# A change to a kernel

A Trainium2 kernel in Tile. Each change is traced through the code before it is run; then its result is given, and at the end why.

## The inputs

From the reference program:

~~~python
D_MODEL = 1024
BATCH = 1
SEQ = 256
DEPTH = 2
HGRN_WIDTH = D_MODEL // 2
HGRN_HEAD_DIM = 128
HGRN_HEADS = HGRN_WIDTH // HGRN_HEAD_DIM
HGRN_CHUNK = 64
HGRN_PROJ = 4 * HGRN_WIDTH
RWKV_WIDTH = D_MODEL // 2
RWKV_HEAD_DIM = 64
RWKV_HEADS = RWKV_WIDTH // RWKV_HEAD_DIM
RWKV_DECAY_LORA = 64
RWKV_AAA_LORA = 64
RWKV_GATE_LORA = 128
RWKV_LN_EPS = 64e-5
RWKV_PROJ = 3 * RWKV_WIDTH + RWKV_DECAY_LORA + RWKV_AAA_LORA + RWKV_GATE_LORA
AR_PROJ = HGRN_PROJ + RWKV_PROJ
ATTN_HEADS = 8
ATTN_HEAD_DIM = D_MODEL // ATTN_HEADS
MOBA_BLOCK = 256
MOBA_TOPK = 3
MOBA_QCHUNK = 64
ROPE_THETA = 10000.0
D_FF = 4 * D_MODEL
PLE_DIM = 256
N_EVEN = (DEPTH + 1) // 2
N_ODD = DEPTH // 2
NORM_EPS = 1e-6
DEPTH_2 = 1
CHUNK = 64
D_MIX = D_MODEL
C_CONV = D_MIX // 4
CONV_WIDTH = 31
N_HEADS = 8
HEAD_DIM = 64
D_ATT = N_HEADS * HEAD_DIM
D_Q_LAT = 256
D_KV_LAT = 128
IDX_HEADS = 8
IDX_DIM = 64
TOPK_MAX = 256
Q_BLOCK = 128
C_POOL = D_MIX // 4
POOL_WINDOWS = (2, 4, 8, 16)
N_GROUPS = 4
def setup_inputs(seed=0):
    out = dict(first_inputs(seed))
    for name, value in second_inputs(seed + 1).items():
        if name != "x":
            out[name + "_2"] = value
    return out
def setup_inputs(seed=0):
    import zlib
    import numpy as np
    out = dict(_drawn_inputs(seed))
    spreads = {}
    factors = {'hgrn_lb': 3.672,
     'hgrn_onorm': 2.802,
     'rwkv_w2': 8.0,
     'rwkv_a2': 3.958,
     'rwkv_kk': 8.0,
     'rwkv_ka': 2.883,
     'rwkv_ln_w': 3.048,
     'rwkv_ln_b': 6.899,
     'q_norm': 8.0,
     'k_norm': 8.0,
     'norm1_g_2': 8.0,
     'conv_b_2': 8.0,
     'conv_ln_g_2': 8.0,
     'conv_ln_b_2': 8.0,
     'q_norm_g_2': 8.0,
     'kv_norm_g_2': 8.0,
     'w_uq_2': 3.973,
     'w_uk_2': 3.839,
     'pool_scale_2': 7.923,
     'norm2_g_2': 6.173,
     'router_g_b_2': 8.0,
     'router_e_b_2': 8.0}
    for name, (base, spread) in spreads.items():
        noise = np.random.default_rng([zlib.crc32(name.encode()), seed]).standard_normal(out[name].shape)
        drawn = base * np.exp(spread * noise) if base else spread * noise
        out[name] = jnp.asarray(drawn.astype(out[name].dtype))
    for name, factor in factors.items():
        out[name] = (out[name] * factor).astype(out[name].dtype)
    return out
~~~

## The kernel

This version passes the check below. Parts that the changes do not touch are left out, as marked.

~~~python
from contextlib import ExitStack
import numpy as np
import concourse.bass as bass
import concourse.tile as tile
from concourse import mybir
from concourse._compat import with_exitstack
F32 = mybir.dt.float32
F32R = mybir.dt.float32r
U8 = mybir.dt.uint8
BF16 = mybir.dt.bfloat16
I32 = mybir.dt.int32
AF = mybir.ActivationFunctionType
ALU = mybir.AluOpType
AX = mybir.AxisListType
PSUM = bass.MemoryType.PSUM
S = 256
D = 1024
KT = 8
# ... lines 19 to 22 left out
def _layout_cols():
    o = 0
    for name, n in (("attn_norm0", 8), ("attn_norm1", 8), ("mlp_norm0", 8), ("mlp_norm1", 8), ("mu", 14),
                    ("w0", 4), ("a0", 4), ("k_k", 4), ("k_a", 4), ("r_k", 4), ("lb", 12), ("norm1_g", 8),
# ... lines 27 to 33 left out
def tile_body(ctx, tc, a, out, stop=None, dbg=None):
    nc = tc.nc
    V, A, G, T = nc.vector, nc.scalar, nc.gpsimd, nc.tensor
    mult, add, sub, amax = ALU.mult, ALU.add, ALU.subtract, ALU.max
    const = ctx.enter_context(tc.tile_pool(name="const", bufs=1))
    keep = ctx.enter_context(tc.tile_pool(name="keep", bufs=1))
    wpool = []
    wsp = []
    w0 = ctx.enter_context(tc.tile_pool(name="w0", bufs=1))
    pa = ctx.enter_context(tc.tile_pool(name="pa", bufs=4, space=PSUM))
# ... lines 44 to 46 left out
    def psb():
        return ppool[0].tile([128, 512], F32, name="pb")
    def psf():
        return ppool[1].tile([128, 512], F32, name="pf")
    def dump(name, ap):
        if dbg is not None and name in dbg:
            nc.sync.dma_start(dbg[name], ap)
    x = keep.tile([128, 2, D], F32, name="x")
    for tb in range(2):
# ... lines 56 to 67 left out
    def row_bcast(pool, name, src, n):
        t = pool.tile([128, n], F32, name=name)
        nc.scalar.dma_start(t, src.partition_broadcast(128))
        return t
    def slab(src, k, n):
        t = wpool[-1].tile([128, k, n], F32, name="w", tag="w", padded_shape=[128, 2048 // n, n])
        nc.sync.dma_start(t, src.rearrange("(k p) n -> p k n", p=128))
        return t
    def split_tile(src, k, n):
        t = wsp[-1].tile([128, 2, k, n], F32R, name="s", tag="s", padded_shape=[128, 2, 1024 // n, n])
        hi, lo = t[:, 0], t[:, 1]
        A.copy(hi, src)
        V.tensor_tensor(lo, src, hi, sub)
        return hi, lo
    def split_rows(src, k, n):
        t = slab(src, k, n)
# ... lines 84 to 89 left out
    def split_cols(src, n):
        t = slab(src, KT, n)
        return [split_tile(t[:, :, c:c + 128], KT, 128) for c in range(0, n, 128)]
# ... lines 93 to 96 left out
    def split(dst, i, src, scale=None, bias=None):
        if scale is None:
            A.copy(dst[0], src)
            V.tensor_tensor(dst[1], src, dst[0], sub)
        else:
            A.activation(dst[0], src, AF.Copy, scale=scale)
            V.scalar_tensor_tensor(dst[1], src, scale, dst[0], op0=mult, op1=sub)
    def pair(name):
        return (w0.tile([128, KT, S], F32R, name=name + "h"), w0.tile([128, KT, S], F32R, name=name + "l"))
    def rsqrt_small(outap, inap, scale, eps):
        n = inap.shape[-1]
        G.tensor_scalar(outap, inap, scale, eps, op0=mult, op1=add)
        G.tensor_tensor(outap, outap, mhalf[:, :n], ALU.pow)
    def token_rstd(name):
        ss = w0.tile([128, 2], F32, name="ss", bufs=2)
        rs = keep.tile([128, 2], F32, name=name)
        for tb in range(2):
            junk = w0.tile([128, D], BF16, name="junk")
            A.activation(junk, x[:, tb, :], AF.Square, accum_out=ss[:, tb:tb + 1])
        rsqrt_small(rs, ss, 1.0 / D, EPS)
        return rs, ss
    def transpose_tokens(src, dst, kts, evac):
        for k0 in range(0, len(kts), 2):
            p = psb()
            for i, kt in enumerate(kts[k0:k0 + 2]):
                for tb in range(2):
                    T.transpose(p[:, i * 256 + tb * 128:i * 256 + tb * 128 + 128], src(tb, kt), ident)
            for i, kt in enumerate(kts[k0:k0 + 2]):
                evac(kt, p[:, i * 256:(i + 1) * 256])
    def alt(i):
        return A if i % 2 else V
    def scaled(i, dst, src, s):
        if i % 2:
            A.activation(dst, src, AF.Copy, scale=s)
        else:
            V.tensor_scalar(dst, src, s, None, op0=mult)
    def plain(i, dst, src):
        if i % 2:
            A.copy(dst, src)
        else:
            V.tensor_copy(dst, src)
    def x_to_features(gain):
        xT = pair("xT")
        def ev(kt, p):
            split((xT[0][:, kt, :], xT[1][:, kt, :]), kt, p, None if gain is None else gain[:, kt:kt + 1])
        transpose_tokens(lambda tb, kt: x[:, tb, kt * 128:(kt + 1) * 128], xT, list(range(KT)), ev)
# ... lines 143 to 149 left out
    def dense_tok(act, nkt, src, ncol, consume):
        for n0 in range(0, ncol, 1024):
# ... lines 152 to 154 left out
            for k0 in range(0, nkt, ks):
                w = split_rows(src[k0 * 128:(k0 + ks) * 128, n0:n0 + nn], ks, nn)
# ... lines 157 to 169 left out
    def dense_tok1(act, nkt, src, consume):
        acc = [psa(), psa()]
        for k0 in range(0, nkt, 4):
            w = slab(src[k0 * 128:(k0 + 4) * 128, :], 4, 512)
# ... lines 174 to 177 left out
        for tb in range(2):
# ... lines 179 to 182 left out
    def mixer0(aT):
        es = ctx.enter_context(ExitStack())
        wpool.append(es.enter_context(tc.tile_pool(name="wp0", bufs=3)))
        ppool.append(es.enter_context(tc.tile_pool(name="pb0", bufs=4, space=PSUM)))
        R = es.enter_context(tc.tile_pool(name="R0", bufs=1))
        RW = es.enter_context(tc.tile_pool(name="R0w", bufs=2))
        def r4(shape, name):
            return R.tile(shape, F32, name=name, tag="r4", bufs=17)
        def h4(shape, name):
            return R.tile(shape, F32, name=name, tag="h4", bufs=8)
        cst = R.tile([128, 642], F32, name="c0")
        nc.scalar.dma_start(cst, a["c0"])
        maskE, maskL, scan0, hind = (cst[:, 0:256], cst[:, 256:384], cst[:, 384:640], cst[:, 640:642])
        lvl = R.tile([128, 15 * 128], U8, name="lvl")
        lvf = wpool[-1].tile([128, 15 * 128], F32, name="lvf", tag="w")
        nc.scalar.dma_start(lvf, a["lvl"])
        V.tensor_copy(lvl, lvf)
        ones64 = R.tile([128, 128], F32, name="ones64")
# ... lines 201 to 205 left out
        g2w = R.tile([128, 512], F32, name="g2w")
        nc.scalar.dma_start(g2w, a["rwkv_g2"])
        rows = row_bcast(R, "rows0", a["rows0"], 1536)
        onorm, ln_w, ln_b = rows[:, 0:512], rows[:, 512:1024], rows[:, 1024:1536]
        omu = R.tile([128, 14], F32, name="omu")
        V.tensor_scalar(omu, col("mu", 0, 14), -1.0, 1.0, op0=mult, op1=add)
        hw0 = R.tile([128, 8], F32, name="hw0")
        V.tensor_scalar(hw0, col("w0", 0, 8), 0.5, None, op0=mult)
        ka2 = R.tile([128, 8], F32, name="ka2")
        V.tensor_scalar(ka2[:, 0:4], col("k_a", 0, 4), 0.5, None, op0=mult)
        V.tensor_scalar(ka2[:, 4:8], col("k_a", 0, 4), -0.5, 1.0, op0=mult, op1=add)
        rkind = R.tile([128, 4, 2], F32, name="rkind")
# ... lines 218 to 221 left out
        lt = R.tile([128, 4, 8], F32, name="lt")
# ... lines 223 to 228 left out
        rs, _ = token_rstd("rs0")
        xn = [r4([128, D], f"xn{tb}") for tb in range(2)]
        for tb in range(2):
            V.tensor_scalar(xn[tb], x[:, tb, :], rs[:, tb:tb + 1], None, op0=mult)
        hT = w0.tile([128, KT, S], F32, name="hT0", tag="xTh")
        transpose_tokens(lambda tb, kt: xn[tb][:, kt * 128:(kt + 1) * 128], hT, list(range(KT)),
                         lambda kt, p: scaled(kt, hT[:, kt, :], p, col("attn_norm0", kt)))
        def proj(c0, use, ps):
            w = slab(a["w_in_ar"][:, c0:c0 + 256], KT, 256)
            for i in range(2):
                p = ps()[:, 0:256]
                mm_feat(p, w, hT, KT, i * 128)
                use(i, p)
        def shifted(dst, p, t):
            e = RW.tile([128, S + 1], F32, name="ext")
# ... lines 244 to 246 left out
        wa = R.tile([128, S], F32, name="wa")
        gd = R.tile([128, S], F32, name="gd")
# ... lines 249 to 267 left out
        for j2 in range(2):
            sq = RW.tile([128, 2, S], F32, name="sq", tag="t2", bufs=4)
# ... lines 270 to 284 left out
        V.tensor_scalar(ta, ta, 0.5, 0.5, op0=mult, op1=add)
# ... lines 286 to 290 left out
        tot = R.tile([128, 8, 2], F32, name="tot")
# ... lines 292 to 298 left out
        pc = R.tile([128, 4], F32, name="pc")
# ... lines 300 to 305 left out
        for m in range(2):
            for h in range(2):
# ... lines 308 to 312 left out
                bd.append(t)
# ... lines 314 to 316 left out
        rh = r4([128, 4, S], "rh")
        V.tensor_tensor(rh, rx, eL, mult)
        V.tensor_tensor(rx, rx, kp, mult)
        bon = R.tile([128, 2, 8], F32, name="bon")
# ... lines 321 to 327 left out
        for m in range(2):
            f = RW.tile([128, 4, 128], F32, name="bkf", tag="t2", bufs=4)
# ... lines 330 to 341 left out
        for b in range(2):
# ... lines 343 to 354 left out
            for j in range(4):
                js = slice(2 * j, 2 * j + 2)
                for m in range(2):
                    p = psb()
                    for h in range(2):
                        for q, r in enumerate((al, rh)):
# ... lines 361 to 370 left out
        for l in range(1, 7):
            for b in range(2):
                for hh in range(2):
                    hs = slice(4 * hh, 4 * hh + 4)
                    Wm = RW.tile([128, 4, 128], F32, name="Wm", bufs=3)
# ... lines 376 to 408 left out
        Sbd = R.tile([128, 4, 128], F32, name="Sbd")
        G.memset(Sbd[0:64, :, 64:128], 0.0)
        G.memset(Sbd[64:128, :, 0:64], 0.0)
        for b in range(2):
            bs = slice(b * 128, b * 128 + 128)
            X = RW.tile([128, 512], F32, name="X", tag="t2", bufs=4)
            SA = RW.tile([128, 512], F32, name="SA", tag="t2", bufs=4)
# ... lines 416 to 441 left out
            for j in range(4):
                if b:
                    T.matmul(py[:, j * 128:(j + 1) * 128], rh[:, j, bs], Sbd[:, j, :], start=True, stop=False,
# ... lines 445 to 450 left out
            st = RW.tile([128, 8, 4], F32, name="st")
            y = RW.tile([128, 512], F32, name="y", tag="t2", bufs=4)
            y2 = RW.tile([128, 512], F32, name="y2", tag="t2", bufs=4)
# ... lines 454 to 485 left out
        for j2 in range(2):
            def useq(i, p):
                th = RW.tile([128, S], F32, name="th")
                A.activation(th, p, AF.Tanh, scale=0.5)
                V.scalar_tensor_tensor(q[:, 2 * j2 + i, :], th, 1.0, p, op0=add, op1=mult)
# ... lines 491 to 495 left out
        def useg(tb, h, p):
            th = RW.tile([128, 512], F32, name="thg", tag="t2", bufs=4)
            A.activation(th, p, AF.Tanh, scale=0.5)
            V.scalar_tensor_tensor(hg[:, tb, :], th, 1.0, p, op0=add, op1=mult)
            G.tensor_tensor(hg[:, tb, :], hg[:, tb, :], onorm, mult)
        dense_tok1(hT, KT, a["w_in_ar"][:, 1024:1536], usev)
        dense_tok1(hT, KT, a["w_in_ar"][:, 1536:2048], useg)
        ST = h4([128, 2, 4, 128], "ST")
        STx = R.tile([128, 4, 128], F32, name="STx")
# ... lines 505 to 551 left out
        for b in range(2):
# ... lines 553 to 558 left out
            st = RW.tile([128, 4, 2], F32, name="hst")
            o = RW.tile([128, 512], F32, name="ho", tag="t2", bufs=4)
# ... lines 561 to 572 left out
        es.close()
    def ffn(l):
        rs, _ = token_rstd(f"rsf{l}")
        rs2 = keep.tile([128, 2], F32, name=f"rsf2{l}")
        G.tensor_tensor(rs2, rs, rs, mult)
# ... lines 578 to 580 left out
        def up(j):
# ... lines 582 to 585 left out
            mm_feat3(p, wu.pop(j), xT, KT)
            r = work.tile([128, S], F32, name="relu")
            A.activation(r, p, AF.Relu)
            u = work.tile([128, S], F32, name="u")
            uh = work.tile([128, S], F32R, name="uh", bufs=3)
            ul = work.tile([128, S], F32R, name="ul", bufs=3)
            V.scalar_tensor_tensor(u, p, 0.0, r, op0=amax, op1=mult)
            A.copy(uh, u)
            G.tensor_tensor(ul, u, uh, sub)
            us[j] = uh, ul
        def down(j):
            if j % 2 == 0:
                for i, w in enumerate(split_rows(a["w_down"][l][j * 128:(j + 2) * 128, :], 2, 1024)):
                    wd[j + i] = w
            w, (uh, ul) = wd.pop(j), us.pop(j)
            for tb in range(2):
                ts = slice(tb * 128, tb * 128 + 128)
                for h in range(2):
                    hs = slice(h * 512, h * 512 + 512)
                    mm3(acc[tb][h], (uh[:, ts], ul[:, ts]), (w[0][:, hs], w[1][:, hs]), j == 0, j == 31)
        up(0)
        for j in range(32):
            if j < 31:
                up(j + 1)
            down(j)
        for h in range(2):
# ... lines 612 to 622 stand in the diff
        ss = work.tile([128, 2, 2], F32, name="pss")
        rh = keep.tile([128, 2], F32, name=f"rh{l}")
        for tb in range(2):
            for h in range(2):
                p = psb()
                for k in range(2):
                    T.matmul(p, pT[:, k, tb * 128:(tb + 1) * 128], w[:, k, h * 512:(h + 1) * 512],
                             start=(k == 0), stop=(k == 1))
                junk = work.tile([128, 512], BF16, name="junk2")
                A.activation(junk, p, AF.Square, accum_out=ss[:, tb, h:h + 1])
                V.tensor_tensor(pg[:, tb, h * 512:(h + 1) * 512], p, gr[:, h * 512:(h + 1) * 512], mult)
# ... lines 634 to 639 stand in the diff
            A.activation(th, p, AF.Tanh, scale=0.5)
            V.scalar_tensor_tensor(th, th, 1.0, pg[:, tb, h * 512:(h + 1) * 512], op0=add, op1=mult)
            xs = x[:, tb, h * 512:(h + 1) * 512]
            V.scalar_tensor_tensor(xs, th, rh[:, tb:tb + 1], xs, op0=mult, op1=add)
        dense_tok(xT, KT, a["ple_gate"][l], D, gate)
    def attention(oT):
        es = ctx.enter_context(ExitStack())
        R = es.enter_context(tc.tile_pool(name="R1", bufs=1))
        RW = es.enter_context(tc.tile_pool(name="R1w", bufs=3))
        rot = R.tile([128, 2, 2, 64], F32, name="rot")
        nc.scalar.dma_start(rot, a["rot"].rearrange("p (a b f) -> p a b f", a=2, b=2))
        cm = R.tile([128, 128], F32, name="cm")
        nc.scalar.dma_start(cm, a["causal"])
        gains = row_bcast(R, "gains", a["qkn"], 256)
        tab = R.tile([128, 2, 2, 2, 128], F32, name="tab")
        for m in range(2):
            for tb in range(2):
                g1, g2 = gains[:, m * 128:m * 128 + 64], gains[:, m * 128 + 64:m * 128 + 128]
                cos, sin = rot[:, 0, tb, :], rot[:, 1, tb, :]
                G.tensor_tensor(tab[:, m, 0, tb, 0:64], g1, cos, mult)
                G.tensor_tensor(tab[:, m, 0, tb, 64:128], g2, cos, mult)
                V.scalar_tensor_tensor(tab[:, m, 1, tb, 0:64], g2, -1.0, sin, op0=mult, op1=mult)
                G.tensor_tensor(tab[:, m, 1, tb, 64:128], g1, sin, mult)
        rs, ss = token_rstd("rs1")
        epsx = R.tile([128, 2], F32, name="epsx")
        G.tensor_scalar(epsx, ss, EPS / D, EPS * EPS, op0=mult, op1=add)
        xT = x_to_features(col("attn_norm1", 0, 8))
        v = R.tile([128, 2, D], F32, name="v")
        qk = {}
        rr = R.tile([128, 2, 2, 8], F32, name="rr")
        def usev(tb, h, p):
            A.activation(v[:, tb, h * 512:(h + 1) * 512], p, AF.Copy, scale=rs[:, tb:tb + 1])
        def useqk(m, half):
            def use(tb, _, p):
                sq = RW.tile([128, 512], F32, name="sq", bufs=2)
# ... lines 675 to 679 left out
                d = qk[m, tb, half] = R.tile([128, 512], F32, name="qk", bufs=6)
# ... lines 681 to 691 left out
        def head(h):
# ... lines 693 to 698 left out
            t = RW.tile([128, 512], F32, name="qkT")
# ... lines 700 to 704 left out
            e = RW.tile([128, 384], F32, name="e")
            st = RW.tile([128, 12], F32, name="ast")
# ... lines 707 to 717 left out
            V.reciprocal(st[:, 10:12], st[:, 6:8])
            V.tensor_scalar(e[:, 0:128], e[:, 0:128], st[:, 10:11], None, op0=mult)
            V.tensor_scalar(e[:, 128:384], e[:, 128:384], st[:, 11:12], None, op0=mult)
            p = psb()
            for i, o in enumerate((0, 2, 1)):
                T.transpose(p[:, i * 128:(i + 1) * 128], e[:, o * 128:(o + 1) * 128], ident)
            eT = RW.tile([128, 384], F32, name="eT")
            A.copy(eT, p[:, 0:384])
            p = psb()
            T.matmul(p[:, 0:256], v[:, 0, hs], eT[:, 0:256], start=True, stop=True)
            T.matmul(p[:, 128:256], v[:, 1, hs], eT[:, 256:384], start=False, stop=True, skip_group_check=True)
            split((oT[0][:, h, :], oT[1][:, h, :]), h, p[:, 0:256])
        dense_tok(xT, KT, a["w_qkv"][:, 2048:3072], 1024, usev)
        for half in range(2):
            for m in range(2):
                o = m * 1024 + half * 512
                dense_tok(xT, KT, a["w_qkv"][:, o:o + 512], 512, useqk(m, half))
            for h in range(4):
                head(4 * half + h)
        es.close()
    def modulation(R):
        th = R.tile([128, 8], F32, name="cth")
        cond = R.tile([128, 8, 32], F32, name="cond")
        A.activation(th, col("c", 0, 8), AF.Tanh, scale=0.5)
        V.scalar_tensor_tensor(th, th, 1.0, col("c", 0, 8), op0=add, op1=mult)
        V.tensor_scalar(cond, th[:, :, None].to_broadcast([128, 8, 32]), 0.5, None, op0=mult)
# ... lines 744 to 768 stand in the diff
        return mc.rearrange("p g (s h) i -> p (g s) (h i)", s=2), gates, part
    def second(R, mcf, gates, yT):
# ... lines 771 to 776 stand in the diff
        nc.scalar.dma_start(smallw, a["smallw"])
        w_uq = smallw[:, 0:1024].rearrange("p (k n) -> p k n", k=2)
        w_uk, w_uv = smallw[:, 1024:1536], smallw[:, 1536:2048]
        pool_w = smallw[:, 2048:2304].rearrange("p (i n) -> p i n", i=2)
        c2 = R2.tile([128, 128 + 512], F32, name="c2")
        nc.scalar.dma_start(c2, a["c2"])
# ... lines 783 to 805 stand in the diff
        G.memset(kib[0:64, 1, :], 0.0)
        def use0(i, p):
            if i == 0:
                A.copy(ck, p)
            else:
                V.tensor_copy(kib[0:64, 0, :], p[0:64, :])
                V.tensor_copy(kib[64:128, 1, :], p[64:128, :])
        proj(0, use0)
        qi = R2.tile([128, 4, S], F32, name="qi")
        for j2 in range(2):
            proj(256 + 256 * j2, lambda i, p: plain(i, qi[:, 2 * j2 + i, :], p))
        wf8 = R2.tile([8, S], F32, name="wf8")
        proj(1792, lambda i, p: V.tensor_scalar(wf8, p[0:8, :], 512.0 ** -0.5, None, op0=mult), 1)
        p = psb()
        for tb in range(2):
            T.transpose(p[:, tb * 8:tb * 8 + 8], wf8[:, tb * 128:(tb + 1) * 128], ident[0:8, 0:8])
        wit = R2.tile([128, 2, 8], F32, name="wit")
        V.tensor_copy(wit, p[:, 0:16].rearrange("p (b h) -> p b h", b=2))
        sel = []
        for b in range(2):
            nk = 128 * (b + 1)
            sc = R2.tile([128, nk], F32, name=f"sc{b}")
            for j in range(4):
                p = psb()
                p2 = p[:, 0:2 * nk].rearrange("p (h k) -> p h k", h=2)
                T.matmul(p2, qi[:, j, b * 128:(b + 1) * 128], kib[:, :, 0:nk], start=True, stop=True)
                rel = RW.tile([128, 2, 256], F32, name="rel")
# ... lines 833 to 840 left out
            for r in range(8):
                m8 = RW.tile([128, 8], F32, name="m8")
# ... lines 843 to 845 left out
            sel.append(sc)
        cg = t2([128, 2, S], "cg")
        csq = t2([128, 2, S], "csq")
# ... lines 849 to 852 left out
        rq = R2.tile([128, 2], F32, name="rq")
        p = psb()
        for tb in range(2):
# ... lines 856 to 860 left out
        qT = R2.tile([128, 4, S], F32, name="qT")
# ... lines 862 to 866 left out
        for tb in range(2):
            T.transpose(p[:, tb * 128:(tb + 1) * 128], ck[:, tb * 128:(tb + 1) * 128], ident)
        ks = R2.tile([128, 4], F32, name="ks")
        for tb in range(2):
            junk = RW.tile([128, 128], BF16, name="kj")
            A.activation(junk, p[:, tb * 128:(tb + 1) * 128], AF.Square, accum_out=ks[:, tb:tb + 1])
        rsqrt_small(ks[:, 2:4], ks[:, 0:2], 1.0 / 128, EPS)
        kn = R2.tile([128, 2, 128], F32, name="kn")
        for tb in range(2):
            V.scalar_tensor_tensor(kn[:, tb, :], p[:, tb * 128:(tb + 1) * 128], ks[:, 2 + tb:3 + tb], kvg, op0=mult, op1=mult)
        p = psb()
        for tb in range(2):
            T.transpose(p[:, tb * 128:(tb + 1) * 128], kn[:, tb, :], ident)
        ckT = R2.tile([128, S], F32, name="ckT")
        A.copy(ckT, p[:, 0:256])
        kbd = []
        for j in range(4):
            t = t2([128, 2, S], f"kbd{j}")
            kbd.append(t)
# ... lines 886 to 891 left out
        vv = R2.tile([128, 2, 512], F32, name="vv")
# ... lines 893 to 896 left out
        for j in range(4):
            e = RW.tile([128, 2, 384], F32, name="de")
            for b in range(2):
# ... lines 900 to 904 left out
                st = RW.tile([128, 8], F32, name="dst")
# ... lines 906 to 915 left out
            for i in range(2):
# ... lines 917 to 919 left out
                eT = RW.tile([128, 384], F32, name="deT")
# ... lines 921 to 927 left out
        u = R2.tile([128, 2, 30 + S], F32, name="u")
        G.memset(u[:, :, 0:30], 0.0)
        av = t2([128, 2, S], "av")
        proj(1024, lambda i, p: A.copy(av[:, i, :], p))
        def useg(i, p):
            th = RW.tile([128, S], F32, name="cgt")
            A.activation(th, p, AF.Tanh, scale=0.5)
            V.scalar_tensor_tensor(u[:, i, 30:], th, 1.0, av[:, i, :], op0=add, op1=mult)
        proj(1280, useg)
        ckh = R2.tile([128, 2, 31], F32, name="ckh")
        V.tensor_scalar(ckh, col("conv_k", 0, 62).rearrange("p (i w) -> p i w", i=2), 0.5, None, op0=mult)
        cv = t2([128, 2, S], "cv")
# ... lines 940 to 945 left out
        hln = R2.tile([128, 4], F32, name="hln")
# ... lines 947 to 949 left out
        for tb in range(2):
            for i in range(2):
                T.transpose(p[:, tb * 256 + i * 128:tb * 256 + (i + 1) * 128], cv[:, i, tb * 128:(tb + 1) * 128], ident)
        ct = t2([128, 2, 256], "ct")
        bs_ = R2.tile([128, 2, 6], F32, name="bns")
        mv = R2.tile([128, 2, 4], F32, name="mv")
        for tb in range(2):
# ... lines 957 to 960 left out
        for tb in range(2):
# ... lines 962 to 966 left out
        for i in range(2):
            yh = RW.tile([128, S], F32, name="yh")
            th = RW.tile([128, S], F32, name="cgt")
            V.tensor_scalar(yh, p[:, i * 256:(i + 1) * 256], hln[:, i:i + 1], hln[:, 2 + i:3 + i], op0=mult, op1=add)
            A.activation(th, yh, AF.Tanh)
            V.scalar_tensor_tensor(yh, th, 1.0, yh, op0=add, op1=mult)
            split((yT[0][:, i, :], yT[1][:, i, :]), i, yh)
        pe = R2.tile([128, 2, 16 + S], F32, name="pe")
        s2 = R2.tile([128, 2, 16 + S], F32, name="s2")
        s4 = R2.tile([128, 2, 16 + S], F32, name="s4")
        G.memset(pe[:, :, 0:16], 0.0)
        proj(1536, lambda i, p: plain(i, pe[:, i, 16:], p))
        G.memset(s2[:, :, 0:16], 0.0)
        G.memset(s4[:, :, 0:16], 0.0)
        G.tensor_tensor(s2[:, :, 1:], pe[:, :, 1:], pe[:, :, 0:15 + S], add)
        G.tensor_tensor(s4[:, :, 2:], s2[:, :, 2:], s2[:, :, 0:14 + S], add)
        G.tensor_tensor(s2[:, 1, 4:], s4[:, 1, 4:], s4[:, 1, 0:12 + S], add)
        G.tensor_copy(s2[64:128, 0, :], s4[64:128, 0, :])
        G.tensor_copy(s4[64:128, 1, :], s2[64:128, 1, :])
        G.tensor_tensor(s2[64:128, 1, 8:], s4[64:128, 1, 8:], s4[64:128, 1, 0:8 + S], add)
        pm = t2([128, 2, S], "pm")
        G.tensor_tensor(pm, s2[:, :, 16:], pinv, mult)
        G.tensor_tensor(pm, pm, pe[:, :, 16:], sub)
        for i in range(2):
            p = psb()
# ... lines 992 to 998 stand in the diff
        return es, mixres
    def moe(R, mcf, gates):
        es = ctx.enter_context(ExitStack())
        R3 = es.enter_context(tc.tile_pool(name="R3", bufs=1))
        RW = es.enter_context(tc.tile_pool(name="R3w", bufs=2))
        gs = R3.tile([128, 8], F32, name="gs3")
        V.scalar_tensor_tensor(gs, mcf[:, 4, :], 1.0, col("norm2_g", 0, 8), op0=add, op1=mult)
        sh = mcf[:, 3, :]
        c3 = R3.tile([128, 36 + 128 + 128 + 32 + 32], F32, name="c3")
        nc.scalar.dma_start(c3, a["c3"])
        iota, tri, base32, gbase = c3[:, 0:128], c3[:, 128:256], c3[:, 256:288], c3[:, 288:320]
        rb = row_bcast(R3, "rb", a["router_b"], 36)
        rw = R3.tile([128, 8, 36], F32, name="rw")
        nc.scalar.dma_start(rw, a["router_w"].rearrange("(k p) n -> p k n", p=128))
        rs, _ = token_rstd("rs3")
        xn = R3.tile([128, 2, D], F32, name="xn3")
        for tb in range(2):
            V.tensor_scalar(xn[:, tb, :], x[:, tb, :], rs[:, tb:tb + 1], None, op0=mult)
        hT = w0.tile([128, KT, S], F32, name="hT3", tag="xTh")
        def affine(i, dst, p, kt):
            if i % 2:
                A.activation(dst, p, AF.Identity, scale=gs[:, kt:kt + 1], bias=sh[:, kt:kt + 1])
            else:
                V.tensor_scalar(dst, p, gs[:, kt:kt + 1], sh[:, kt:kt + 1], op0=mult, op1=add)
        transpose_tokens(lambda tb, kt: xn[:, tb, kt * 128:(kt + 1) * 128], hT, list(range(KT)),
                         lambda kt, p: affine(kt, hT[:, kt, :], p, kt))
        lg = R3.tile([128, 2, 36], F32, name="lg")
        p = psb()
        for tb in range(2):
            for k in range(KT):
                T.matmul(p[:, tb * 36:tb * 36 + 36], hT[:, k, tb * 128:(tb + 1) * 128], rw[:, k, :],
                         start=(k == 0), stop=(k == KT - 1))
        V.tensor_tensor(lg, p[:, 0:72].rearrange("p (b n) -> p b n", b=2), rb[:, None, :].to_broadcast([128, 2, 36]), add)
        dump("lg", lg)
        s1 = R3.tile([128, 2, 8], F32, name="s1")
        t4 = R3.tile([128, 2, 4], F32, name="t4")
        go = R3.tile([128, 2, 4], F32, name="go")
        el = R3.tile([128, 2, 8], F32, name="el")
        t32 = R3.tile([128, 2, 32], F32, name="t32")
        oh = R3.tile([128, 2, 2, 8], F32, name="oh")
        cs = R3.tile([128, 2, 8], F32, name="cs")
        OH = R3.tile([128, 2, 2, 32], F32, name="OH")
        M = R3.tile([128, 2, 32], F32, name="M")
        bc = lambda ap, n: ap.to_broadcast([128, 2, n])
        def first_max(dst, src, mx, n):
            V.tensor_reduce(mx, src, AX.X, amax)
            V.tensor_tensor(dst, src, bc(mx, n), ALU.is_equal)
# ... lines 1046 to 1061 left out
        gt = R3.tile([128, 2, 2], F32, name="gt3")
# ... lines 1063 to 1072 left out
        T.matmul(p[:, 32:64], tri, M[:, 1, :], start=True, stop=False)
        T.matmul(p[:, 32:64], ones, M[:, 0, :], start=False, stop=True)
        T.matmul(p[:, 64:96], ones, M[:, 0, :], start=True, stop=False)
        T.matmul(p[:, 64:96], ones, M[:, 1, :], start=False, stop=True)
        rk = R3.tile([128, 3, 32], F32, name="rk")
        V.tensor_copy(rk, p[:, 0:96].rearrange("p (b n) -> p b n", b=3))
        over = R3.tile([128, 2, 32], F32, name="over")
        slot = R3.tile([128, 2, 2], F32, name="slot")
        V.tensor_tensor(t32, rk[:, 0:2, :], base32[:, None, :].to_broadcast([128, 2, 32]), add)
        for r in range(1, 8):
            V.tensor_scalar(over, rk[:, 0:2, :], 32.0 * r, 992.0, op0=ALU.is_ge, op1=mult)
            V.tensor_tensor(t32, t32, over, add)
        for k in range(2):
            V.tensor_tensor(over, t32, OH[:, :, k, :], mult)
            V.tensor_reduce(slot[:, :, k:k + 1], over, AX.X, add)
        dump("slot", slot)
        dump("gt", gt)
        cmax = R3.tile([128, 9], F32, name="cmax")
        cint = R3.tile([128, 1], I32, name="cint")
        V.tensor_reduce(cmax[:, 0:1], rk[:, 2, :], AX.X, amax)
        for r in range(1, 8):
            V.tensor_scalar(cmax[:, r:r + 1], cmax[:, 0:1], 32.0 * r, None, op0=ALU.is_gt)
        V.tensor_reduce(cmax[:, 8:9], cmax[:, 1:8], AX.X, add)
        V.tensor_copy(cint, cmax[:, 8:9])
        more = R3.tile([128, 4], F32, name="more")
        V.tensor_scalar(more, slot.rearrange("p b k -> p (b k)"), -1024.0, None, op0=add)
# ... lines 1099 to 1104 stand in the diff
            o2 = RW.tile([128, 2, 128], F32, name="o2")
            for tb in range(2):
                c0, c1 = sl[:, 2 * tb:2 * tb + 1], sl[:, 2 * tb + 1:2 * tb + 2]
                V.tensor_scalar(oo[:, tb, :], iota, c0, None, op0=ALU.is_equal)
                V.scalar_tensor_tensor(oo[:, tb, :], iota, c1, oo[:, tb, :], op0=ALU.is_equal, op1=add)
                V.tensor_scalar(og[:, tb, :], iota, c0, gt[:, tb, 0:1], op0=ALU.is_equal, op1=mult)
                V.tensor_scalar(o2[:, tb, :], iota, c1, gt[:, tb, 1:2], op0=ALU.is_equal, op1=mult)
                V.tensor_tensor(og[:, tb, :], og[:, tb, :], o2[:, tb, :], add)
            xg = RW.tile([128, 8, 128], F32, name="xg")
            for k0 in range(0, 8, 4):
                p = psb()
                for i in range(4):
                    for tb in range(2):
                        T.matmul(p[:, i * 128:(i + 1) * 128], xn[:, tb, (k0 + i) * 128:(k0 + i + 1) * 128], oo[:, tb, :],
                                 start=(tb == 0), stop=(tb == 1))
                for i in range(4):
                    affine(i, xg[:, k0 + i, :], p[:, i * 128:(i + 1) * 128], k0 + i)
            hp = []
# ... lines 1123 to 1130 stand in the diff
                hp.append(p)
            th = RW.tile([128, 512], F32, name="mth")
            A.activation(th, hp[0], AF.Tanh, scale=0.5)
            V.scalar_tensor_tensor(th, th, 1.0, hp[0], op0=add, op1=mult)
            V.scalar_tensor_tensor(th, th, 0.5, hp[1], op0=mult, op1=mult)
            p = psb()
            for i in range(4):
                T.transpose(p[:, i * 128:(i + 1) * 128], th[:, i * 128:(i + 1) * 128], ident)
            ht = RW.tile([128, 4, 128], F32, name="ht")
            A.copy(ht, p.rearrange("p (i s) -> p i s", i=4))
            p = psb()
            for tb in range(2):
                T.transpose(p[:, tb * 128:(tb + 1) * 128], og[:, tb, :], ident)
            ogT = RW.tile([128, 256], F32, name="ogT")
            A.copy(ogT, p[:, 0:256])
# ... lines 1146 to 1153 stand in the diff
                y = RW.tile([128, 512], F32, name="y3")
                A.copy(y, p)
                for tb in range(2):
                    T.matmul(acc[tb][h], ogT[:, tb * 128:(tb + 1) * 128], y, start=first, stop=last)
# ... lines 1158 to 1169 stand in the diff
        rounds = nc.values_load(cint[0:1, 0:1], min_val=0, max_val=7)
        with tc.If(rounds > 0):
            with tc.For_i(0, rounds, 1):
                with tc.For_i(0, 32, 4) as e0:
                    acc = [[psa() for h in range(2)] for tb in range(2)]
                    es4 = bass.ds(e0, 4)
                    group(more, a["exp_w1"][es4], a["exp_w3"][es4], a["exp_w2"][es4], acc, True, True)
# ... lines 1177 to 1188 stand in the diff
    mixer0(aT)
# ... lines 1190 to 1230 stand in the diff
    def fcol(v):
        return np.ascontiguousarray(v.reshape(-1, 128).T)
    mu = g["rwkv_mu"][0]
    parts = {
        "attn_norm0": fcol(g["attn_norm"][0]), "attn_norm1": fcol(g["attn_norm"][1]),
        "mlp_norm0": fcol(g["mlp_norm"][0]), "mlp_norm1": fcol(g["mlp_norm"][1]),
        "mu": fcol(np.concatenate([mu[1536:1792], mu[512:1024], mu[0:512], mu[1024:1536]])),
        "w0": fcol(g["rwkv_w0"][0]), "a0": fcol(g["rwkv_a0"][0]), "k_k": fcol(g["rwkv_kk"][0]),
        "k_a": fcol(g["rwkv_ka"][0]), "r_k": fcol(g["rwkv_rk"][0]),
        "lb": np.ascontiguousarray(g["hgrn_lb"].reshape(3, 4, 128).transpose(2, 1, 0)).reshape(128, 12),
        "norm1_g": fcol(g["norm1_g_2"][0]), "norm2_g": fcol(g["norm2_g_2"][0]), "cq_g": fcol(g["q_norm_g_2"][0]),
        "conv_k": np.ascontiguousarray(g["conv_k_2"][0].reshape(31, 2, 128).transpose(2, 1, 0)).reshape(128, 62),
        "conv_b": fcol(g["conv_b_2"][0]), "conv_ln_g": fcol(g["conv_ln_g_2"][0]),
        "conv_ln_b": fcol(g["conv_ln_b_2"][0]), "pool_scale": fcol(g["pool_scale_2"][0]), "c": fcol(g["c_2"][0]),
    }
    d = {"x": g["x"][0], "cols": np.concatenate([parts[n] for n in COLS], 1)}
    i = np.arange(128)
    d["ident"] = np.eye(128, dtype=f)
    s, t = i[:, None], i[None, :]
    scan0 = np.broadcast_to((np.arange(S) % 64 != 0), (128, S))
    hind = (i[:, None] // 64 == np.arange(2)[None, :])
    d["c0"] = np.concatenate([s < t, s <= t, s > t, scan0, hind], 1).astype(f)
    up = [((s ^ t) >> l == 1) & (s < t) for l in range(7)]
    d["lvl"] = np.concatenate(up + [m.T for m in up] + [s == t], 1).astype(f)
    lora = np.zeros((128, 2, 512), f)
    lora[0:64, 0] = g["rwkv_w2"][0]
# ... lines 1257 to 1264 left out
    d["ple_proj"], d["ple_norm"], d["ple_gate"] = g["ple_proj"], g["ple_norm"], g["ple_gate"]
# ... lines 1266 to 1276 left out
    d["w_z"] = np.concatenate([w[:, 768:896], ki, ki, w[:, 896:1408], w[:, 512:768], w[:, 0:512], w[:, 1480:1736],
                               w[:, 1472:1480], np.zeros((D, 120), f)], 1)
# ... lines 1279 to 1291 left out
    d["router_w"] = np.concatenate([g["router_g_w_2"][0], g["router_e_w_2"][0].reshape(D, 32)], 1)
# ... lines 1293 to 1297 left out
    d["final_g"] = g["final_g_2"]
    return d
def kernel(**inputs):
# ... lines 1301 to 1306 left out
    for name, v in host(inputs).items():
        v = np.ascontiguousarray(v)
        arrays[f"in_{name}_dram"] = v
        args[name] = nc.dram_tensor(f"in_{name}_dram", v.shape, _mybir.dt.from_np(v.dtype), kind="ExternalInput").ap()
    out = nc.dram_tensor("out_0_dram", (S, D), F32, kind="ExternalOutput").ap()
# ... lines 1312 to 1314 left out
    return r.results[0]["out_0_dram"].reshape(1, S, D)
~~~

## The check

Each version is built for the chip and then run in the instruction-level simulator with its race detector on. The run must end, and the outputs must be finite and agree with the reference within bounds. A version can fail by a data race, a semaphore race, a deadlock, NaN or inf, wrong values, a read of memory that it has not written, or a refusal by the build. The simulator fills memory that was never written with NaN and refuses most reads of bytes that still belong to an earlier tile. Tile gives a tile its slot at its first write; tiles of one tag take their slots in the order in which the code first writes them, while other ready work may be reordered; a deadlock over slots is found when the kernel is built. The race detector takes semaphore waits and drains, with what follows from them, as order. Queue order serves between TensorE's matmuls and transposes, except in the row-tile case below; on another engine it does not order a compute instruction's write after an earlier compute instruction's read, whatever the distance. It also counts as data races, when nothing orders them, two engines on one PSUM bank and 32-partition quadrant, reads included; two matmuls from different row tiles of one tiling mode into one bank and quadrant; and two Pool instructions in which different Q7 cores both read or both write the same 16 partitions, the cores being counted from each operand's start partition. A wait on an engine's compute instruction covers its earlier compute instructions. Most reads of SBUF or PSUM bytes last written under another tensor's name are refused, padding included.

## Change 1, to the kernel above

~~~diff
--- before.py
+++ after.py
@@ -612,11 +612,10 @@
             for tb in range(2):
                 xs = x[:, tb, h * 512:(h + 1) * 512]
                 V.scalar_tensor_tensor(xs, acc[tb][h], rs2[:, tb:tb + 1], xs, op0=mult, op1=add)
-    def ple(l):
+    def ple_rows(l):
         pT = work.tile([128, 2, S], F32, name="pT")
         nc.scalar.dma_start(pT, a["pT"][l].rearrange("(k p) t -> p k t", p=128))
-        w = wf.tile([128, 2, D], F32, name="wf", tag="wf")
-        nc.sync.dma_start(w, a["ple_proj"][l].rearrange("(k p) n -> p k n", p=128))
+        w = slab(a["ple_proj"][l], 2, D)
         gr = work.tile([128, D], F32, name="rowb", bufs=1)
         nc.scalar.dma_start(gr, a["ple_norm"][l].partition_broadcast(128))
         pg = work.tile([128, 2, D], F32, name="pg", bufs=1)
@@ -634,6 +633,9 @@
         G.tensor_tensor(rh, ss[:, :, 0], ss[:, :, 1], add)
         rsqrt_small(rh, rh, 1.0 / D, EPS)
         G.tensor_scalar(rh, rh, 0.5, None, op0=mult)
+        return pg, rh
+    def ple(l, rows):
+        pg, rh = rows
         xT = x_to_features(None)
         def gate(tb, h, p):
             th = work.tile([128, 512], F32, name="th")
@@ -744,25 +746,25 @@
         mc = R.tile([128, 3, 4, 4], F32, name="mc")
         gates = [R.tile([128, D], F32, name=f"gate{n}") for n in range(2)]
         def part(g):
-            mb = R.tile([128, 512], F32, name="mb")
+            mb = R.tile([128, 512], F32, name="mb", bufs=2)
             for q in range(4):
                 nc.scalar.dma_start(mb[32 * q:32 * q + 32], a["mod_b"][g * 2048 + q * 512:g * 2048 + q * 512 + 512].partition_broadcast(32))
-            p = psb()
+            p = psf()
             for k in range(KT):
-                w = wf.tile([128, 2048], F32, name="wf", tag="wf")
+                w = wm.tile([128, 2048], F32, name="wm", tag="w")
                 nc.sync.dma_start(w, a["mod_w"][k * 128:(k + 1) * 128, g * 2048:(g + 1) * 2048])
                 for q in range(4):
                     T.matmul(p[32 * q:32 * q + 32, :], cond[:, k, :], w[:, q * 512:(q + 1) * 512],
                              start=(k == 0), stop=(k == KT - 1))
             V.tensor_tensor(mb, p, mb, add)
-            p = psb()
+            p = psf()
             for i in range(4):
                 T.transpose(p[:, i * 128:(i + 1) * 128], mb[:, i * 128:(i + 1) * 128], ident)
             V.tensor_copy(mc[:, g], p.rearrange("p (i q r) -> p q i r", i=4, q=4)[:, :, :, 0])
             for n, (gg, q0) in enumerate(((1, 0), (2, 2))):
                 for i in range(2):
                     if gg == g:
-                        p = psb()
+                        p = psf()
                         T.matmul(p, ident[:, 32 * (q0 + i):32 * (q0 + i) + 1].to_broadcast([128, 128]), mb,
                                  start=True, stop=True)
                         A.copy(gates[n][:, i * 512:(i + 1) * 512], p)
@@ -771,6 +773,8 @@
         es = ctx.enter_context(ExitStack())
         R2 = es.enter_context(tc.tile_pool(name="R2", bufs=1))
         RW = es.enter_context(tc.tile_pool(name="R2w", bufs=2))
+        def t2(shape, name):
+            return R2.tile(shape, F32, name=name, tag="t2", bufs=9)
         gs = R2.tile([128, 8], F32, name="gs")
         V.scalar_tensor_tensor(gs, mcf[:, 1, :], 1.0, col("norm1_g", 0, 8), op0=add, op1=mult)
         smallw = R2.tile([128, 2304], F32, name="smallw")
@@ -783,23 +787,23 @@
         dmask, pinv = c2[:, 0:128], c2[:, 128:640].rearrange("p (i t) -> p i t", i=2)
         kvg = row_bcast(R2, "kvg", a["kv_g"], 128)
         rs, _ = token_rstd("rs2")
-        xn = [wf.tile([128, D], F32, name="xnw", tag="wf") for tb in range(2)]
-        for tb in range(2):
-            V.tensor_scalar(xn[tb], x[:, tb, :], rs[:, tb:tb + 1], None, op0=mult)
+        xn = {}
+        for h in range(2):
+            for tb in range(2):
+                t = xn[tb, h] = t2([128, 2, S], "xn").rearrange("p a b -> p (a b)")
+                V.tensor_scalar(t, x[:, tb, h * 512:(h + 1) * 512], rs[:, tb:tb + 1], None, op0=mult)
         hT = pair("xT")
         def ev(kt, p):
             t = RW.tile([128, S], F32, name="hf")
             V.tensor_scalar(t, p, gs[:, kt:kt + 1], mcf[:, 0, kt:kt + 1], op0=mult, op1=add)
             split((hT[0][:, kt, :], hT[1][:, kt, :]), kt, t)
-        transpose_tokens(lambda tb, kt: xn[tb][:, kt * 128:(kt + 1) * 128], None, list(range(KT)), ev)
+        transpose_tokens(lambda tb, kt: xn[tb, kt // 4][:, kt % 4 * 128:(kt % 4 + 1) * 128], None, list(range(KT)), ev)
         def proj(c0, use, n=2):
             w = split_cols(a["w_z"][:, c0:c0 + 128 * n], 128 * n)
             for i in range(n):
                 p = psb()[:, 0:256]
                 mm_feat3(p, w[i], hT, KT)
                 use(i, p)
-        def t2(shape, name):
-            return R2.tile(shape, F32, name=name, tag="t2", bufs=9)
         ck = R2.tile([128, S], F32, name="ck")
         kib = t2([128, 2, S], "kib")
         G.memset(kib[64:128, 0, :], 0.0)
@@ -992,7 +996,7 @@
             T.matmul(p[:, 0:256], pool_w[:, i, :], pm[:, i, :], start=True, stop=True)
             split((yT[0][:, 6 + i, :], yT[1][:, 6 + i, :]), i, p[:, 0:256], col("pool_scale", i))
         def mixres(tb, h, p):
-            t = work.tile([128, 512], F32, name="th")
+            t = t2([128, 2, S], "mix").rearrange("p a b -> p (a b)")
             hs = slice(h * 512, h * 512 + 512)
             V.tensor_tensor(t, p, gates[0][:, hs], mult)
             V.tensor_tensor(x[:, tb, hs], x[:, tb, hs], t, add)
@@ -1099,6 +1103,15 @@
         sg = R3.tile([128, 8, 4], F32, name="sg")
         V.tensor_tensor(sg, slot.rearrange("p b k -> p (b k)")[:, None, :].to_broadcast([128, 8, 4]),
                         gbase.rearrange("p (g c) -> p g c", g=8), sub)
+        slots = ([(wm, "w")] * 2 + [(we, "w")] * 4 + [(wpool[-1], "w")] * 3 + [(wsp[-1], "s")] * 4
+                 )
+        turn = [0]
+        def expert(src):
+            pool, tag = slots[turn[0] % len(slots)]
+            turn[0] += 1
+            t = pool.tile([128, 4, 512], F32, name="ew", tag=tag)
+            nc.sync.dma_start(t, src.rearrange("e p n -> p e n"))
+            return t
         def group(sl, w1, w3, w2, acc, first, last):
             oo = RW.tile([128, 2, 128], F32, name="oo")
             og = RW.tile([128, 2, 128], F32, name="og")
@@ -1123,8 +1136,7 @@
             for w in (w1, w3):
                 p = psb()
                 for k in range(KT):
-                    t = wpool[-1].tile([128, 4, 512], F32, name="w", tag="w")
-                    nc.sync.dma_start(t, w[:, k * 128:(k + 1) * 128, :].rearrange("e p n -> p e n"))
+                    t = expert(w[:, k * 128:(k + 1) * 128, :])
                     for e in range(4):
                         T.matmul(p[32 * e:32 * e + 32, :], xg[:, k, 32 * e:32 * e + 32], t[:, e, :],
                                  start=(k == 0), stop=(k == KT - 1))
@@ -1146,8 +1158,7 @@
             for h in range(2):
                 p = psb()
                 for i in range(4):
-                    t = wpool[-1].tile([128, 4, 512], F32, name="w", tag="w")
-                    nc.sync.dma_start(t, w2[:, i * 128:(i + 1) * 128, h * 512:(h + 1) * 512].rearrange("e p n -> p e n"))
+                    t = expert(w2[:, i * 128:(i + 1) * 128, h * 512:(h + 1) * 512])
                     for e in range(4):
                         T.matmul(p[32 * e:32 * e + 32, :], ht[:, i, 32 * e:32 * e + 32], t[:, e, :],
                                  start=(i == 0), stop=(i == 3))
@@ -1158,12 +1169,15 @@
         def add_moe(acc):
             for h in range(2):
                 for tb in range(2):
-                    t = work.tile([128, 512], F32, name="th")
+                    t = RW.tile([128, 512], F32, name="mth")
                     hs = slice(h * 512, h * 512 + 512)
                     V.tensor_tensor(t, acc[tb][h], gates[1][:, hs], mult)
                     V.tensor_tensor(x[:, tb, hs], x[:, tb, hs], t, add)
         acc = [[psa() for h in range(2)] for tb in range(2)]
         for g in range(8):
+            if g == 7:
+                fg = wm.tile([128, D], F32, name="fg", tag="w", padded_shape=[128, 2048])
+                nc.scalar.dma_start(fg, a["final_g"].partition_broadcast(128))
             es4 = slice(4 * g, 4 * g + 4)
             group(sg[:, g, :], a["exp_w1"][es4], a["exp_w3"][es4], a["exp_w2"][es4], acc, g == 0, g == 7)
         add_moe(acc)
@@ -1177,12 +1191,9 @@
                     add_moe(acc)
                     V.tensor_scalar(more, more, -128.0, None, op0=add)
         es.close()
-    def finish():
-        fg = work.tile([128, D], F32, name="rowb", bufs=1)
-        nc.scalar.dma_start(fg, a["final_g"].partition_broadcast(128))
         rs, _ = token_rstd("rs4")
         for tb in range(2):
-            o = work.tile([128, D], F32, name="o")
+            o = wsp[-1].tile([128, D], F32, name="o", tag="s")
             V.scalar_tensor_tensor(o, x[:, tb, :], rs[:, tb:tb + 1], fg, op0=mult, op1=mult)
             nc.sync.dma_start(out[tb * 128:(tb + 1) * 128, :], o)
     aT = pair("aT")
@@ -1190,41 +1201,38 @@
     ppool[:] = [ctx.enter_context(tc.tile_pool(name="pb", bufs=3, space=PSUM)),
                 ctx.enter_context(tc.tile_pool(name="pf", bufs=1, space=PSUM))]
     RM = ctx.enter_context(tc.tile_pool(name="RM", bufs=1, reuse_waits="tile"))
-    ew = ctx.enter_context(ExitStack())
-    wpool.append(ew.enter_context(tc.tile_pool(name="wp", bufs=3, reuse_waits="tile")))
-    wsp.append(ew.enter_context(tc.tile_pool(name="ws", bufs=4, reuse_waits="tile")))
-    wf = ew.enter_context(tc.tile_pool(name="wf", bufs=2, reuse_waits="tile"))
+    wm = ctx.enter_context(tc.tile_pool(name="wm", bufs=2, reuse_waits="tile"))
+    wpool.append(ctx.enter_context(tc.tile_pool(name="wp", bufs=3, reuse_waits="tile")))
+    wsp.append(ctx.enter_context(tc.tile_pool(name="ws", bufs=4, reuse_waits="tile")))
     e1 = ctx.enter_context(ExitStack())
     work = e1.enter_context(tc.tile_pool(name="work1", bufs=2, reuse_waits="tile"))
     dense_tok(aT, KT, a["w_out_ar"], D, residual)
     dump("x1", x)
+    rows = ple_rows(0)
     ffn(0)
     dump("x2", x)
-    ple(0)
+    ple(0, rows)
     dump("x3", x)
+    mcf, gates, part = modulation(RM)
     oT = pair("aT")
     attention(oT)
     dense_tok(oT, KT, a["w_o"], D, residual)
     dump("x4", x)
-    mcf, gates, part = modulation(RM)
+    part(0)
+    rows = ple_rows(1)
     ffn(1)
-    ple(1)
+    ple(1, rows)
     dump("x5", x)
+    part(1)
+    part(2)
     e1.close()
-    part(0)
     yT = pair("aT")
     es, mixres = second(RM, mcf, gates, yT)
-    part(1)
-    part(2)
-    work = es.enter_context(tc.tile_pool(name="work2", bufs=2, reuse_waits="tile"))
     dense_tok(yT, KT, a["w_out2"], D, mixres)
     es.close()
-    ew.close()
     dump("x6", x)
-    work = ctx.enter_context(tc.tile_pool(name="work3", bufs=2, reuse_waits="tile"))
-    wpool.append(ctx.enter_context(tc.tile_pool(name="we", bufs=10, reuse_waits="tile")))
+    we = ctx.enter_context(tc.tile_pool(name="we", bufs=4, reuse_waits="tile"))
     moe(RM, mcf, gates)
-    finish()
 def host(inputs):
     f = np.float32
     g = {k: np.asarray(v) for k, v in inputs.items()}
~~~

### Trace

1. Inventory, in diff order.
 - `ple` splits into `ple_rows` and `ple`; the projection weight moves from pool `wf` to a `slab`.
 - `part`: `mb` gets two buffers, PSUM moves from `psb` to `psf`, weights go to `wm`.
 - `second`: `t2` is defined earlier, and `xn` becomes four `t2` tiles.
 - `mixres` uses a `t2` tile.
 - `moe`: `expert` cycles over 13 slots, `add_moe` uses `mth`, and `fg` is loaded at g == 7 into `wm`.
 - `finish` folds into `moe`, with `o` in the `s` tag.
 - Driver: `wm`, `wp`, `ws` stay open to the end, `we` shrinks from 10 to 4, and calls are reordered.

2. Names. `wm` and `we` are locals of `tile_body`, read by closures. `wm` is bound before the first `part`, and `we` before `moe(...)`. `work` is bound before `ple_rows(0)`, and no printed use follows `e1.close()`: `mixres`, `add_moe` and the output now use other pools. `fg` is bound at g = 7 of `range(8)`, always reached. `turn` is a list, so it mutates legally. Names resolve.

3. `slab(a["ple_proj"][l], 2, D)`: padded shape is [128, 2048//1024 = 2, 1024], and the rearrange matches the old one. It returns [128,2,1024], and `w[:, k, h*512:...]` fits. Is it the wrong `wpool[-1]`? The last append is `wp`, and no later append remains. Correct pool.

4. Does `ple_rows` before `ffn` change values? It reads `pT`, `ple_proj` and `ple_norm`, none depending on `x`. `pg` and `rh{l}` live through `ffn`; `pg` has `bufs=1`, and its second tile is written in `ple_rows(1)`, after `ple(0, rows)` has read the first. `rowb` likewise is released by its last `tensor_tensor`. No cycle and same values.

5. `part` on `psf`, one bank. Trip g=0: eight k, four q matmuls fill quadrants 0, 32, 64, 96, each started at k = 0. The zero region on trn2 is the bank times the quadrants written, as the Trainium skill's PSUM page states, so q = 1's start leaves q = 0 alone. Then `V.tensor_tensor(mb, p, mb, add)` releases the bank before the transposes' `psf()`, which `V.tensor_copy(mc...)` releases. Gate matmuls (g = 1: i = 0, 1; g = 2 likewise) each end in `A.copy`. Only one is live at any time; each read depends on nothing later in that tag. One bank suffices.

6. Does `mcf` get read before it is written? Calls: `part(0)` before `ffn(1)`, `part(1)`, `part(2)` before `second`. First reader is `mcf[:, 1, :]` in `second`, and the gates are read in `mixres` and `add_moe`. All writers precede. `cond` is written in `modulation`, called before attention.

7. `xn` in `second`: tile (tb, h) holds columns h·512 to h·512+511. For kt=0: tile h=0, columns 0:128. For kt=5: h = 1, local 1·128 = 128, global 640 = 5·128. For kt=7: local 384:512. Right. Slots: four of nine, then `kib`, two for `cg`/`csq`, and `kbd` four. The xn tiles are read only by the transposes, which wait for nothing that is later in the tag, so they free. After that `kib`+`cg`+`csq`+four `kbd` is seven at most. `mix` arrives after those are read, with R2 open until `es.close()` following `dense_tok`. No slot deadlock.

8. `expert`: tile [128,4,512] is 8192 B. The `s` slot is 2·1024·4 = 8192 B, and the `w` slots are 8192 B. The DMA fills all 2048 floats, so no matmul reads bytes under an older name. Group: 8+8+8 = 24 calls. Group 0 runs turns 0–23; turn 13 returns to `wm`. Turn 191 ends the eight groups, and the loop body is traced once from 192 (index 10). Every tile is released after its four matmuls.

9. `fg` holds one `wm` slot from g = 7 to the last output. Question: does a later `wm` tile need that slot? Slots come from a free pool, not a fixed rotation. Turns in g = 7 and in the body use the other `wm` slot one at a time, each freed by its matmuls. `fg` itself waits on earlier experts only. No cycle.

10. `add_moe` takes `mth`, [128,512], same shape as in `group`, two slots, R3w still open. `o` [128,D] is 4096 B in an 8192 B slot, fully written before its DMA. `fg` is [128,D] padded to 2048. `token_rstd("rs4")` uses `w0` and `keep`, both open.

11. Space, limit 224−16, about 208 KiB (about 212,800 B). Common: constants about 1760 (allocation lines left out), `keep` 8544, `w0` 34880, RM 13536 with the second `mb`. Sum 58720.
 - MoE: 13·8192 = 106496, R3 13632, R3w 28672. Total 207520, spare about 5,300.
 - `second`: 58720 + 73728 + R2 58016 + R2w 20096 = 210560. It fits.
 - Attention: 58720 + 73728 + work1 32832 + R1 27296 + R1w 19648 = 212224, spare only about 600.

12. Can the unseen constants eat about 600? The passing version's `second` held 210560 − 2048 (`mb`) + 4096 (`work2` `th`) = 212608 on the same base, so unseen common bytes are at most about 200. Attention then stands at about 212,400 or less. Attention's own left-out lines could hold a small tile; the old version bounds that with constants to about 2,600, too little for an extra three-buffer [128,512] tile. Tight, but it fits on printed lines.

13. Ordering where bytes are reused: `we` lies over closed R2 space, and expert DMAs over old `ws` slots. Tile emits the waits for both. No hand-written semaphore exists. `V` with PSUM input always has one PSUM operand (`p, mb`; `p, gates`), and Pool touches SBUF only (`ss`, `rh`).

14. Weighing: no certain fault found. Riskiest new access is the `fg` tile parked in `wm` across the dynamic loop, closed by each expert tile's release after its four matmuls. The next risk is attention's space total, which would be a build refusal. The forecast is a pass.

Verdict before the run: it passes the check (chance of passing: 80 in 100).

### Result

The version deadlocked.

~~~text
DeadlockException: Deadlock detected!
Tile ew_10071 (needed by I-9983, BassTileConditionalBlock from kernel.py::1185) is waiting for a slot of tag 'w' of pool 'wm' (bufs=2); only 1 of that tag's slots is held (by fg_9743), but this control-flow block can't start until as many are free as its body uses.
If the tiles on a line above must be live at the same time, raise bufs= for their tag or give some of them another tag.
  line 1320, in kernel: with _tile.TileContext(nc) as tc:
~~~

## Trying a fix

The message says that the conditional block needs tag `w` of pool `wm` for `ew_10071`, that the tag has `bufs=2`, and that `fg_9743` holds 1 slot. `fg` is written at `g == 7` and last read by the output after the block, so it outlives `tc.If(rounds > 0)`. The body's `group` makes 24 `expert` calls, turns 192 to 215; modulo 13, turns 195, 196, 208 and 209 fall on `wm`. This block starts only when as many `wm` slots are free as its body uses, so two are wanted and `fg` leaves one. Placing `fg` in `wm` set this off. A repair must keep the body off `wm`. Dropping its two entries before the block does that and keeps the early `fg` load.

~~~diff
--- before.py
+++ after.py
@@ -1182,4 +1182,5 @@
             group(sg[:, g, :], a["exp_w1"][es4], a["exp_w3"][es4], a["exp_w2"][es4], acc, g == 0, g == 7)
         add_moe(acc)
+        del slots[:2]
         rounds = nc.values_load(cint[0:1, 0:1], min_val=0, max_val=7)
         with tc.If(rounds > 0):
~~~

The eight unrolled groups keep 13 slots; the body then cycles over 11, four in `we`, three in `wp` and four in `ws`. Their tiles are all freed by matmuls before the block, and `o` takes its `s` slots after it, so nothing held is wanted inside. No bytes are added. What remains is a fault that the deadlock hid, such as attention's narrow space or a race in the reordered calls; that risk is moderate. Chance of passing: 83 in 100.

The patched version passed the check.

The run confirms the cure for the check; the patched version was not run on a chip. It bears out that the block no longer waits for a slot held by `fg`, and the 13 slots of the eight static groups and the early `fg` load stay. Given up are the two `wm` slots for the loop body, which cycles over 11. No explicit order is added, but in the body the cycle of slots comes round after 11 calls instead of 13. No second fault showed. The try's sentence "A repair must keep the body off `wm`" is too strong: loading `fg` after the block would also leave both slots free when the block starts.

## Why change 1 failed

The deciding rule is in the message: a control-flow block starts only when as many slots of a tag are free as its body uses, not counting those already held by tiles that are used in it. `fg` is written before the block and read only after it, so it holds one `wm` slot throughout. The block wants both `wm` slots, and the slot of `fg` is freed only after the block, so neither can go first.

The earlier passing kernel loaded `fg` in `finish()`, after `moe`, under `rowb`, and the body's experts used only `we`.

On a chip. The build stops while the instructions are being ordered, so no program exists and nothing reaches a chip.

On a chip. The build stops while the instructions are being ordered, so no program exists and nothing reaches a chip.

The trace in hindsight. Step 9 went wrong: "Turns in g = 7 and in the body use the other `wm` slot one at a time". That holds for g = 7, but it treated the body's tiles as if they too were allocated singly, as in straight-line code. That a Tile `If` is scheduled as a discrete unit was not applied, so the step's "No cycle" is false too.

Step 8 had already worked out index 10 but did not carry it on to indices 0 and 1. Step 14 chose the right access, then closed it with the release after four matmuls, which frees the experts and not `fg`.

Step 7's "seven at most" is right for the tiles that it names, but it does not bound the tag. It leaves out `av`, `cv`, `ct` and `pm`, which share tag `t2`. The message says nothing against that tag, and the patched version passed with it unchanged.

To carry over. When a tile is made to live across a control-flow block such as `tc.If`, count the slots of its tag that the block's body uses. Add those held by tiles written before the block, not used in it and still to be read after it. This sum must not exceed `bufs`, even if the same code outside a block could pass its tiles through fewer slots one at a time.
